# A change to a kernel

A Trainium2 kernel in raw Bass. Each change is traced through the code before it is run; then its result is given, and at the end why.

## The inputs

From the reference program:

~~~python
D_MODEL = 1024
BATCH = 1
SEQ = 512
DEPTH = 1
N_META = 16
SB_BLOCK = 128
PAD = SB_BLOCK - N_META
SB_HEADS = 8
SB_HEAD_DIM = 64
SB_WIDTH = SB_HEADS * SB_HEAD_DIM
DN_HEADS = 8
DN_HEAD_DIM = 64
DN_WIDTH = DN_HEADS * DN_HEAD_DIM
DN_CONV = 4
DN_CHUNK = 64
PEER_HEADS = 8
PEER_N_KEYS = 128
PEER_N_EXPERTS = PEER_N_KEYS * PEER_N_KEYS
PEER_QUERY_DIM = 256
PEER_HALF = PEER_QUERY_DIM // 2
PEER_TOPK = 16
PEER_TOKEN_BLOCK = 256
EPS = 1e-6
IN_SPLITS = [SB_WIDTH, SB_WIDTH, SB_WIDTH, 3 * DN_WIDTH, DN_WIDTH, DN_HEADS, DN_HEADS, D_MODEL, D_MODEL]
IN_COLS = sum(IN_SPLITS)
kernel_name = "hybrid_stickbreak_gdn_peer_block"
_drawn_inputs = setup_inputs
def setup_inputs(seed: int = 0) -> dict:
    key = jax.random.key(seed)
    ks = jax.random.split(key, 20)
    f32 = jnp.float32
    def nrm(k, shape, s):
        return jax.random.normal(k, shape, f32) * s
    dt = jnp.exp(jax.random.uniform(ks[8], (DEPTH, DN_HEADS), f32, np.log(1e-3), np.log(1e-1)))
    return {
        "x": nrm(ks[0], (BATCH, SEQ, D_MODEL), 1.0),
        "meta_tokens": nrm(ks[1], (N_META, D_MODEL), 1.0),
        "norm1_g": 1.0 + nrm(ks[2], (DEPTH, D_MODEL), 0.02),
        "w_in": nrm(ks[3], (DEPTH, D_MODEL, IN_COLS), D_MODEL ** -0.5),
        "sb_q_norm_g": 1.0 + nrm(ks[4], (DEPTH, SB_HEAD_DIM), 0.02),
        "sb_k_norm_g": 1.0 + nrm(ks[5], (DEPTH, SB_HEAD_DIM), 0.02),
        "dn_conv_w": nrm(ks[6], (DEPTH, DN_CONV, 3 * DN_WIDTH), DN_CONV ** -0.5),
        "dn_a_log": jnp.log(jax.random.uniform(ks[7], (DEPTH, DN_HEADS), f32, 1.0, 16.0)),
        "dn_dt_bias": dt + jnp.log(-jnp.expm1(-dt)),
        "dn_out_norm_g": 1.0 + nrm(ks[9], (DEPTH, DN_HEAD_DIM), 0.02),
        "w_sb_out": nrm(ks[10], (DEPTH, SB_WIDTH, D_MODEL), SB_WIDTH ** -0.5),
        "w_dn_out": nrm(ks[11], (DEPTH, DN_WIDTH, D_MODEL), DN_WIDTH ** -0.5),
        "w_o": nrm(ks[12], (DEPTH, D_MODEL, D_MODEL), D_MODEL ** -0.5),
        "norm2_g": 1.0 + nrm(ks[13], (DEPTH, D_MODEL), 0.02),
        "peer_w_q": nrm(ks[14], (DEPTH, D_MODEL, PEER_HEADS * PEER_QUERY_DIM), D_MODEL ** -0.5),
        "peer_sub_keys": nrm(ks[15], (DEPTH, 2, PEER_N_KEYS, PEER_HALF), PEER_HALF ** -0.5),
        "peer_u": nrm(ks[16], (DEPTH, PEER_N_EXPERTS, D_MODEL), D_MODEL ** -0.5),
        "peer_v": nrm(ks[17], (DEPTH, PEER_N_EXPERTS, D_MODEL), 0.5),
    }
def setup_inputs(seed=0):
    import zlib
    import numpy as np
    out = dict(_drawn_inputs(seed))
    spreads = {}
    factors = {'sb_q_norm_g': 4.344, 'sb_k_norm_g': 4.16, 'dn_out_norm_g': 2.833}
    for name, (base, spread) in spreads.items():
        noise = np.random.default_rng([zlib.crc32(name.encode()), seed]).standard_normal(out[name].shape)
        drawn = base * np.exp(spread * noise) if base else spread * noise
        out[name] = __import__('jax').numpy.asarray(drawn.astype(out[name].dtype))
    for name, factor in factors.items():
        out[name] = (out[name] * factor).astype(out[name].dtype)
    return out
~~~

## The kernel

This version passes the check below. Parts that the changes do not touch are left out, as marked.

~~~python
import itertools
import math
from contextlib import ExitStack
import concourse.bass as bass
from concourse import mybir
ALU = mybir.AluOpType
ACT = mybir.ActivationFunctionType
F32 = mybir.dt.float32
F32R = mybir.dt.float32r
F16 = mybir.dt.float16
U32 = mybir.dt.uint32
AX_X = mybir.AxisListType.X
P = 128
D = 1024
DC = D // P
META = 16
SEQ = 512
TOK = META + SEQ
NT = SEQ // P
HEADS = 8
HD = 64
PAIRS = HEADS // 2
EPS = 1e-6
KEYS = 128
TOPK = 16
HK = HEADS * TOPK
# ... lines 27 to 34 left out
class Turn:
    def __init__(self, eng, sem):
        self.eng, self.sem, self.base, self.count = eng, sem, 0, 0
    def __call__(self, instruction):
        self.count += 1
        instruction.then_inc(self.sem, 1)
    def wait(self):
        self.eng.wait_ge(self.sem, self.base + self.count)
# ... lines 43 to 45 left out
def products(nc, out, stationary, moving, first, last):
    (sh, sl), (mh, ml) = stationary, moving
    nc.tensor.matmul(out, sh, mh, start=first, stop=False)
    nc.tensor.matmul(out, sh, ml, start=False, stop=False)
    return nc.tensor.matmul(out, sl, mh, start=False, stop=last)
def constants(nc, ctx, c):
# ... lines 52 to 58 stand in the diff
    c["gains"] = sb(ctx, "gains", [P, DC])
    c["small"] = sb(ctx, "small", [P, 28])
    c["conv_w"] = sb(ctx, "conv_w", [P, 3, PAIRS, 4])
FRONT_RING = 3
MID = TOK // 2
# ... lines 64 to 78 left out
CHUNKS = chunk_list()
# ... lines 80 to 95 left out
A_OFF = {4: 0, 3: 128, 2: 384, 1: 768, 0: 1280}
# ... lines 97 to 99 left out
class Plan:
    def __init__(self):
# ... lines 102 to 106 left out
        self.steps, self.split, self.take = {}, {}, {}
# ... lines 108 to 110 left out
        for at, (i, name, count) in enumerate(order):
            if name == "end":
                count = 8 * len(CHUNKS)
            while count and j < quota[i]:
# ... lines 115 to 119 left out
                k, count = k + n, count - n
# ... lines 121 to 132 left out
def front(nc, c, ap, gates_dram, mixed_dram):
    with ExitStack() as own:
        sb = lambda name, shape, dt=F32: c["sb"](own, name, shape, dt)
        sem = lambda name: own.enter_context(nc.semaphore(name))
        def in_place(name, low_name, shape):
            with ExitStack() as raw:
                whole = c["sb"](raw, name, shape)
            return whole, sb(low_name, shape, F32R)
        c["levels"] = sb("levels", [P, LEVELS, P])
        xh = sb("xh", [P, DC, TOK], F32R)
        x, xl = in_place("x", "xl", [P, DC, TOK])
        ring_h = sb("ring_h", [P, FRONT_RING, DC, P], F32R)
        ring, ring_l = in_place("ring", "ring_l", [P, FRONT_RING, DC, P])
# ... lines 146 to 184 left out
        ml = sb("level_mt", [P, 2, NT + 1, 2, P])
# ... lines 186 to 202 left out
        S = {name: sem(name) for name in names}
# ... lines 204 to 376 left out
        def _(act):
# ... lines 378 to 424 left out
            for i in range(PAIRS):
# ... lines 426 to 488 left out
                for u, (unit, a) in enumerate(UNITS):
# ... lines 490 to 497 left out
                    elif unit == "z":
                        e, kb = ATT[a]
                        r, q0 = tile_rows(kb), first_query(kb)
                        part = az[0:r, a % 2, q0:]
# ... lines 502 to 535 left out
        def _(dve):
            turn = Turn(dve, dve_steps)
# ... lines 538 to 565 left out
            def convolve(i, ws):
                done = {}
# ... lines 568 to 584 left out
            for k in range(DC):
                dve.wait_ge(S["x_hi"], k + 1)
                dve.wait_ge(S["squared"], k + 1)
                inc(nc.vector.scalar_tensor_tensor(out=xl[:, k, :], in0=x[:, k, :], scalar=c["gains"][:, k:k + 1],
                                                   in1=xh[:, k, :].bitcast(F32), op0=ALU.mult, op1=ALU.subtract), "x_lo")
                dve.wait_ge(S["v_hi"], k + 1)
# ... lines 591 to 597 stand in the diff
            dve.wait_ge(S["norm_roots"], 1)
            for t, n in enumerate((1, 2, 3, 4, 0)):
# ... lines 600 to 735 left out
                    inc(nc.vector.tensor_tensor(xx[0:r, n, :, 1, 0:r], both(c["ident"][0:r, 0:r], 2),
                                                ml[0:r, 0, n, :, 0:r], ALU.subtract), "xt_ready")
# ... lines 738 to 795 left out
        def _(pe):
# ... lines 797 to 856 left out
            for i in range(PAIRS):
# ... lines 858 to 895 left out
                    nc.tensor.transpose(bank[:, 4, (n - 1) * P:n * P], kq[:, n, 0, :], c["ident"][:, :])
                    nc.tensor.transpose(bank[:, 2, (n - 1) * P:n * P], act_[:, 2, lo:hi], c["ident"][:, :])
                nc.tensor.transpose(bank[0:META, 5, 0:P], kq[:, 0, 0, 0:META], c["ident"][:, :])
                inc(nc.tensor.transpose(bank[0:META, 5, P:2 * P], act_[:, 2, 0:META], c["ident"][:, :]), "transposed")
# ... lines 900 to 920 left out
                for u, (unit, a) in enumerate(UNITS):
# ... lines 922 to 950 left out
                    elif unit == "z":
# ... lines 952 to 958 left out
                        inc(mm(bank[0:r, a % 2, q0:], kn[half(e), lo:hi], qn[half(e), q0:], start=True, stop=False,
                               skip_group_check=True), "z_scores")
# ... lines 961 to 1003 left out
                for n in range(NT + 1):
                    r = tile_rows(n)
                    if n:
# ... lines 1007 to 1010 left out
                        inc(mm(bank[:, v_bank(n), 0:P], wt[:, n, :], state[:, n, :], start=False, stop=True,
                               skip_group_check=True), "v_new_ready")
                        mm(bank[:, 1, (n - 1) * P:n * P], state[:, n, :], qd[:, n, :], start=True, stop=False,
                           skip_group_check=True)
# ... lines 1015 to 1030 left out
                            inc(last, "o_ready")
                    fill("chain", n, 1)
# ... lines 1033 to 1049 stand in the diff
    N = KEYS
    u_rows, v_dram = ap["peer_u_rows"], ap["peer_v"]
    with ExitStack() as own:
# ... lines 1053 to 1060 stand in the diff
            with ExitStack() as raw_rows:
                mixer_out = c["sb"](raw_rows, "mixer_out", [P, DC, SEQ])
            ol, oh = (c["sb"](one, name, [P, DC, SEQ], F32R) for name in ("ol", "oh"))
            mh_, ml_ = (c["sb"](one, name, [P, DC, SEQ], F32R) for name in ("mixed_hi", "mixed_lo"))
        shared = sb("shared", [P, 2 * HALF_ROWS])
        with ExitStack() as two:
            gates = c["sb"](two, "gates", [P, 2, 2, SEQ])
            parts = c["sb"](two, "gated_parts", [P, 2, 2, SEQ])
            x = c["sb"](two, "x_rows", [P, 2, SEQ])
            sq, sq_sum = c["sb"](two, "h_squares", [P, 2, SEQ]), c["sb"](two, "h_square_sum", [P, SEQ])
# ... lines 1071 to 1087 stand in the diff
            nonlocal at
            size = math.prod(shape)
# ... lines 1090 to 1098 left out
        top = carve([HEADS, TOPK])
        rankf = carve([2, HEADS, TOPK])
# ... lines 1101 to 1116 stand in the diff
        gate_loaded = [sem(f"gate_loaded{k}") for k in range(2)]
        x_loaded = [sem(f"x_again{k}") for k in range(2)]
# ... lines 1119 to 1126 stand in the diff
        def _(sp):
            def load(s):
                r = s % R
                place = raw[:, r, :].rearrange("p (c i) -> p c i", i=P)
                if s >= V:
                    source, place = v_dram[s - V], raw[:, r, :]
                elif s >= U:
                    source = ap["peer_u"][s - U]
                elif s >= QUERY:
                    source = ap["w_q"][s - QUERY]
                else:
                    source = ap["w_mixers"][s] if s < OUT else ap["w_o"][s - OUT]
                sp.dma_start(place, source).then_inc(loaded[r], 16)
            def load_next(s):
                sp.wait_ge(S["lo_done"], s + 1)
                load(s + R)
            def store_acts(j):
# ... lines 1144 to 1152 stand in the diff
                    sp.wait_ge(S["w_lo_done"], j - R + 1)
                sp.wait_ge(acts_stored[r], 16 * (j // R + 1))
                sp.dma_start(acts_in[:, r, :], acts_dram[j]).then_inc(w_loaded[r], 16)
                sp.dma_start(gates_in[:, r, :], gates_dram[j]).then_inc(w_loaded[r], 16)
            load(0)
            for k in range(DC):
                sp.dma_start(mixer_out[:, k, :], mixed[k]).then_inc(mixed_loaded[k], 16)
                if k % 4 == 3:
                    load(k // 4 + 1)
            load(3)
# ... lines 1163 to 1169 stand in the diff
                if j == N:
                    for b in range(2):
                        sp.wait_ge(rows_stored[b], 16 * STORES[b])
                    for w in range(R):
# ... lines 1174 to 1181 stand in the diff
                load_w(j + R)
            for m in range(DC):
                sp.wait_ge(S["y_added"], m + 1)
                sp.dma_start(out[m], h[:, m, :]).then_inc(S["out_stored"], 16)
            sp.wait_ge(S["out_stored"], 16 * DC)
        @block.scalar
        def _(act):
            def hi(s):
                act.wait_ge(loaded[s % R], 16 * (s // R + 1))
                if s >= R:
                    act.wait_ge(S["chunk_used"], s - R + 1)
                nc.scalar.activation(wh[:, s % R, :], raw[:, s % R, :], ACT.Copy).then_inc(S["hi_done"], 1)
            def mixed_row(k):
                act.wait_ge(mixed_loaded[k], 16)
                nc.scalar.activation(oh[:, k, :], mixer_out[:, k, :], ACT.Copy).then_inc(S["mixed_hi"], 1)
            def mix_row(m):
                act.wait_ge(S["mix_ready"], m + 1)
                nc.scalar.activation(mh_[:, m, :], parts[:, m % 2, 0, :], ACT.Copy).then_inc(S["mix_hi"], 1)
            def square(m):
# ... lines 1201 to 1203 left out
                nc.scalar.activation(sq[:, m % 2, :] if m else sq_sum[:, :], h[:, m, :],
                                     ACT.Square).then_inc(S["h_squared"], 1)
# ... lines 1206 to 1212 stand in the diff
                                     ACT.Copy).then_inc(S["score_stored"], 1)
            def gelu(j):
                act.wait_ge(S["chunk_used"], U + j + 1)
                if j >= R:
                    act.wait_ge(acts_stored[j % R], 16 * (j // R))
                nc.scalar.activation(acts[:, j % R, :], ps[:, 6 + j % 2, 0:MANY], ACT.Gelu).then_inc(S["gelu_done"], 1)
            def exponents(i):
# ... lines 1220 to 1226 stand in the diff
                        act.wait_ge(rows_stored[b % 2], 16 * (b // 2))
                    t0 = n * GATE_TOKENS + g * 4
                    nc.scalar.activation(rows[b % 2][:, :, t0:t0 + 4].rearrange("p j t -> p t j"),
                                         ps[:, 4 + g, :].rearrange("p (t j) -> p t j", j=KEYS), ACT.Copy,
# ... lines 1231 to 1236 stand in the diff
            hi(0)
            for k in range(DC):
# ... lines 1239 to 1254 left out
            nc.scalar.activation(rstd[:, :], ps[:, 0, :], ACT.Ln, bias=c["eps"][:, :],
                                 scale=1.0 / D).then_inc(S["root_log"], 1)
# ... lines 1257 to 1259 left out
            for q in range(2 * HEADS):
                hi(QUERY + q + 3)
                if q >= 2:
                    store_scores(q - 2)
                if q < DC:
# ... lines 1265 to 1272 stand in the diff
                if s >= 3:
                    hi(U + s)
                if s < PAIRS_A and s % ROUTE_CHUNKS == ROUTE_CHUNKS - 3:
# ... lines 1276 to 1278 left out
                if s >= 3:
                    gelu(s - 3)
                    if 0 <= s - 3 - PAIRS_A < PAIRS_B:
                        move(s - 3 - PAIRS_A)
            for j in range(N):
                if j + 3 < N:
# ... lines 1285 to 1304 stand in the diff
                for g in range(2):
                    pool.dma_start(gates[:, m % 2, g, :], mix_gates[m + g * DC]).then_inc(gate_loaded[m % 2], 16)
            for m in range(DC):
                if m >= 2:
# ... lines 1309 to 1330 stand in the diff
            def low(s):
                dve.wait_ge(S["hi_done"], s + 1)
                v.tensor_tensor(wl[:, s % R, :], raw[:, s % R, :], wh[:, s % R, :].bitcast(F32),
                                ALU.subtract).then_inc(S["lo_done"], 1)
            def mixed_row(k):
                dve.wait_ge(S["mixed_hi"], k + 1)
                v.tensor_tensor(ol[:, k, :], mixer_out[:, k, :], oh[:, k, :].bitcast(F32),
                                ALU.subtract).then_inc(S["mixed_lo"], 1)
# ... lines 1339 to 1351 left out
            def residual(m):
# ... lines 1353 to 1359 left out
                v.scalar_tensor_tensor(out=ol[:, m, :], in0=h[:, m, :], scalar=gain2(m), in1=oh[:, m, :].bitcast(F32),
                                       op0=ALU.mult, op1=ALU.subtract).then_inc(S["hg_lo"], 1)
            def sum_squares(m):
# ... lines 1363 to 1365 left out
                v.tensor_tensor(sq_sum[:, :], sq_sum[:, :], sq[:, m % 2, :], ALU.add).then_inc(S["h_summed"], 1)
            def norm_row(k):
# ... lines 1368 to 1370 left out
                v.scalar_tensor_tensor(out=normed[:, k % 2, :], in0=h[:, k, :], scalar=gain2(k), in1=rstd[:, :],
# ... lines 1372 to 1378 stand in the diff
                if q >= 2:
                    dve.wait_ge(S["scored"], q - 1)
                v.tensor_tensor(query[:, q % 2, :], ps[:, 2 + q % 2, :], rstd[:, :], ALU.mult).then_inc(S["query_ready"], 1)
            ahead = itertools.chain([None] * 3, range(3, N))
            def low_next():
                j = next(ahead)
                if j is not None:
                    low(U + j)
            count = 0
# ... lines 1388 to 1392 left out
            def best(values, found, index, lo8, middle, end):
# ... lines 1394 to 1400 left out
                if lo8 == 0:
                    end()
                    for x, o in zip(values, found):
                        last = v.match_replace(x, o[:, 0:8], x, -3.0e38)
                    step(last)
# ... lines 1406 to 1415 stand in the diff
                halves = [(hh, k) for hh in range(HEADS) for k in range(2)]
                s = scores[:, i, :, :]
                low_next()
# ... lines 1419 to 1424 left out
                grid = [P, HEADS, TOPK, TOPK]
# ... lines 1426 to 1453 left out
                for k in range(2):
                    v.tensor_reduce(picked[:, k, :].rearrange("p (h k) -> p h k", k=TOPK), square(match[:, k, :, :]),
                                    AX_X, ALU.add)
                low_next()
# ... lines 1458 to 1509 stand in the diff
                if k == 3:
# ... lines 1511 to 1532 left out
            low_next()
# ... lines 1534 to 1539 stand in the diff
            low(V)
# ... lines 1541 to 1545 left out
            for j in range(N):
                if j + 2 < N:
# ... lines 1548 to 1561 stand in the diff
                dve.wait_ge(S["y_done"], m + 1)
                v.tensor_tensor(h[:, m, :], h[:, m, :], ps[:, m, :], ALU.add).then_inc(S["y_added"], 1)
        @block.tensor
        def _(pe):
            def split_weights(s):
                return lambda k: tuple(part[:, s % R, k * P:(k + 1) * P] for part in (wh, wl))
            def mix(m):
                w = split_weights(MIX + m)
                pe.wait_ge(S["lo_done"], MIX + m + 1)
# ... lines 1571 to 1588 left out
            def project_query(q):
# ... lines 1590 to 1604 left out
                last.then_inc(S["chunk_used"], 1)
            def score(q):
# ... lines 1607 to 1609 left out
                for t in range(NT):
                    last = nc.tensor.matmul(ps[:, 4 + q % 2, t * P:(t + 1) * P], query[:, q % 2, t * P:(t + 1) * P],
                                            keys[:, q % 2, :], start=True, stop=True)
# ... lines 1613 to 1633 stand in the diff
                for k in range(3):
                    last = nc.tensor.transpose(ps[:, k, i * P:(i + 1) * P], picked[:, k, :], c["ident"][:, :])
# ... lines 1636 to 1651 stand in the diff
                pe.wait_ge(S["w_lo_done"], j + 1)
                for m in range(DC):
                    if j == 0 and m == 4:
                        pe.wait_ge(S["gates_moved"], 2 * PAIRS_B)
                    if j == 0 and m == 6:
                        pe.wait_ge(S["gelu_done"], N)
                    cols = slice(m * P, (m + 1) * P)
                    last = products(nc, ps[:, m, FEW:], (wh[:, j % R, cols], wl[:, j % R, cols]),
# ... lines 1660 to 1669 stand in the diff
            for m in range(DC):
# ... lines 1671 to 1681 left out
            for j in range(N):
# ... lines 1683 to 1685 left out
                if PAIRS_A <= j < PAIRS_A + PAIRS_B:
                    gates(j - PAIRS_A)
            for j in range(N):
                outputs(j)
# ... lines 1690 to 1696 stand in the diff
        c["dma_sem"] = lambda name: ctx.enter_context(nc.semaphore(name))
        constants(nc, ctx, c)
# ... lines 1699 to 1701 left out
def clear_semaphores(nc):
    numbers = sorted(nc.released_uncleared_semaphores)
    with nc.Block() as block:
        @block.gpsimd
        def _(pool):
            first = 0
            for k, number in enumerate(numbers):
                if k + 1 == len(numbers) or numbers[k + 1] != number + 1:
                    pool.sem_clear(range(numbers[first], number + 1))
                    first = k + 1
def layouts(inputs):
# ... lines 1713 to 1715 left out
    def chunks(m):
        rows, cols = m.shape
# ... lines 1718 to 1722 left out
    col = lambda g: np.concatenate([g, g]).reshape(P, 1)
# ... lines 1724 to 1752 left out
~~~

## The check

Each version is built for the chip and then run in the instruction-level simulator with its race detector on. The run must end, and the outputs must be finite and agree with the reference within bounds. A version can fail by a data race, a semaphore race, a deadlock, NaN or inf, wrong values, a read of memory that it has not written, or a refusal by the build. The simulator fills memory that was never written with NaN and refuses most reads of bytes that still belong to an earlier tile.

## Change 1, to the kernel above

~~~diff
--- before.py
+++ after.py
@@ -52,7 +52,7 @@
     sb = c["sb"]
     for name in ("ones", "negones", "ident", "tri", "neglow", "blocks", "strict"):
         c[name] = sb(ctx, name, [P, P])
-    c["iota"] = sb(ctx, "iota", [P, P], F16)
+    c["iota"] = sb(ctx, "iota", [P, 2 * P], F16)
     c["iotaf"] = sb(ctx, "iotaf", [P, TOPK])
     c["iota_int"] = sb(ctx, "iota_int", [P, P], mybir.dt.int32)
     c["eps"] = sb(ctx, "eps", [P, 1])
@@ -591,7 +591,8 @@
                 inc(nc.vector.tensor_tensor(wv_l[:, k, :], wv[:, k, :], wv_h[:, k, :].bitcast(F32), ALU.subtract), "v_lo")
             turn(nc.vector.tensor_scalar(small[:, 16:17], small[:, 16:17], HD ** -0.5, None, ALU.mult))
             dve.wait_ge(S["consts_ready"], 1)
-            turn(nc.vector.tensor_copy(c["iota"][:, :], c["iota_int"][:, :]))
+            turn(nc.vector.tensor_copy(c["iota"][:, :].rearrange("p (k t) -> p k t", t=2), c["iota_int"][:, :].rearrange(
+                "p (k t) -> p k t", t=1).broadcast_to([P, P, 2])))
             turn(nc.vector.tensor_copy(c["iotaf"][:, :], c["iota_int"][:, 0:TOPK]))
             lo(0)
             lo(1)
@@ -1033,17 +1034,25 @@
                 wait("o_squared", 1)
                 inc(mm(bank[:, 3, :], c["blocks"][:, :], sq[:, 0, 0:SEQ], start=True, stop=True), "o_sum")
                 fill("end")
-FEW = 64
-FOLD = P // FEW
-SLOTS = HK // FOLD
+GROUPS = ((0, 64), (64, 32))
+FEW = sum(count for _, count in GROUPS)
+FIRST_OPS = 48
 MANY = SEQ - FEW
 GATE_TOKENS = 8
-ROUTE_CHUNKS = 15
+ROUTE_CHUNKS = 16
 PAIRS_A = NT * ROUTE_CHUNKS
 PAIRS_B = MANY // GATE_TOKENS
 BLOCK = 64
-STORES = [len(range(b, MANY // BLOCK, 2)) for b in range(2)]
+PER_BLOCK = BLOCK // GATE_TOKENS
+BLOCKS = -(-MANY // BLOCK)
+SHIFT = (BLOCKS * BLOCK - MANY) // GATE_TOKENS
+STORED = MANY - BLOCK
+STORES = [len(range(b, BLOCKS - 1, 2)) for b in range(2)]
 HALF_ROWS = KEYS * BLOCK
+ROW_BANKS = (6, 0)
+FOLDS = sum(P // count for _, count in GROUPS)
+SPREADS = 2 * sum(P // count for _, count in GROUPS)
+GELU_AT = (24, 56)
 MIX, OUT, QUERY, U, V = 0, DC, 2 * DC, 4 * DC, 4 * DC + KEYS
 def back(nc, c, ap, mix_gates, mixed, acts_dram, gates_dram, out):
     R = 4
@@ -1053,8 +1062,9 @@
         sb = lambda name, shape, dt=F32: c["sb"](own, name, shape, dt)
         sem = lambda name: own.enter_context(nc.semaphore(name))
         h = sb("h", [P, DC, SEQ])
-        xh, xl = sb("x2h", [P, DC, SEQ], F32R), sb("x2l", [P, DC, SEQ], F32R)
-        rows_x, fold = sb("few_rows", [P, D]), sb("fold", [P, FEW])
+        xh, xl = sb("x2h", [P, DC, MANY], F32R), sb("x2l", [P, DC, MANY], F32R)
+        rows_x = [sb(f"few_rows{g}", [P, D]) for g in range(len(GROUPS))]
+        fold = sb("fold", [P, FEW])
         raw = sb("raw", [P, R, D])
         wh, wl = sb("expert_hi", [P, R, D], F32R), sb("expert_lo", [P, R, D], F32R)
         with ExitStack() as one:
@@ -1071,17 +1081,22 @@
             rstd, normed = c["sb"](two, "rstd2", [P, SEQ]), c["sb"](two, "normed2", [P, 2, SEQ])
             keys, query = c["sb"](two, "keys", [P, 2, KEYS]), c["sb"](two, "query", [P, 2, SEQ])
         acts = sb("gelu", [P, R, MANY])
-        mh, ml = sb("w_hi", [P, 2, MANY], F32R), sb("w_lo", [P, 2, MANY], F32R)
-        which = sb("few_expert", [P, HK], U32)
-        few_gate, few_act = sb("few_gate", [P, HK]), sb("few_act", [P, SLOTS])
-        first, second, high, low16 = (sb(name, [P, 2, GATE_TOKENS, KEYS], F16)
-                                      for name in ("first_hot", "second_hot", "second_hi", "second_lo"))
+        with ExitStack() as first_half:
+            u_ring = c["sb"](first_half, "u_gathered", [P, 2, D])
+        mh, ml = (sb(name, [P, 2, SEQ], F32R)[:, :, 0:MANY] for name in ("w_hi", "w_lo"))
+        with ExitStack() as second_half:
+            few_ring = c["sb"](second_half, "few_gathered", [P, R, D])
+        hots = [sb(name, [P, 2, GATE_TOKENS // 2, KEYS, 2], F16) for name in ("first_hot", "second_hot", "second_hi",
+                                                                             "second_lo")]
+        first, second, high, low16 = hots
+        few_gate, few_act, which = ([sb(f"{name}{g}", [P, count], dt) for g, (_, count) in enumerate(GROUPS)]
+                                    for name, dt in (("few_gate", F32), ("few_act", F32), ("few_expert", U32)))
+        picked_expert, picked_gate = sb("picked_expert", [P, HK], U32), sb("picked_gate", [P, HK])
         idx = sb("half_index", [P, HEADS, 2, TOPK], U32)
         pos = sb("top_position", [P, HEADS, TOPK], U32)
         rank = sb("half_rank", [P, 2, HEADS, TOPK], U32)
         total = sb("gate_total", [P, HEADS])
-        part16 = sb("gate_part", [P, P], F16)
-        rest = sb("gate_rest", [P, SEQ])
+        cols = sb("hot_cols", [P, 4, SEQ], F16)
         scores = shared[:, HALF_ROWS:].rearrange("p (n s k) -> p n s k", n=NT, k=KEYS)
         at = 0
         def carve(shape):
@@ -1101,16 +1116,23 @@
         picked = carve([3, HK])
         whole = shared[:, at:at + P]
         rows = [shared[:, b * HALF_ROWS:(b + 1) * HALF_ROWS].rearrange("p (j t) -> p j t", t=BLOCK) for b in range(2)]
-        acts_in = shared[:, 0:R * MANY].rearrange("p (r t) -> p r t", t=MANY)
-        gates_in = shared[:, R * MANY:2 * R * MANY].rearrange("p (r t) -> p r t", t=MANY)
-        few_ring = shared[:, 8 * SEQ:8 * SEQ + R * D].rearrange("p (r d) -> p r d", d=D)
-        few_y = shared[:, 8 * SEQ + R * D:8 * SEQ + (R + 1) * D]
+        kept = rows[(BLOCKS - 1) % 2]
+        free = (BLOCKS % 2) * HALF_ROWS
+        acts_in = shared[:, free:free + R * MANY].rearrange("p (r t) -> p r t", t=MANY)
+        free += R * MANY
+        gates_in = shared[:, free:free + R * STORED].rearrange("p (r t) -> p r t", t=STORED)
+        free += R * STORED
+        few_y = [shared[:, free + g * D:free + (g + 1) * D] for g in range(len(GROUPS))]
+        few_ops = [(table, g, m) for table in "uv" for g, (_, count) in enumerate(GROUPS) for m in range(count)]
+        few_last = few_ops[FIRST_OPS:]
+        few_done = lambda table, g: few_ops.index((table, g, GROUPS[g][1] - 1)) + 1
         gain2 = lambda k: c["small"][:, 19 + k:20 + k]
         ps = own.enter_context(nc.psum_tensor("psE", [P, 8, 512], F32))
         loaded = [sem(f"raw_loaded{r}") for r in range(R)]
         acts_stored = [sem(f"acts_stored{r}") for r in range(R)]
         rows_stored = [sem(f"rows_stored{b}") for b in range(2)]
         w_loaded = [sem(f"w_loaded{r}") for r in range(R)]
+        u_gathered = [sem(f"u_gathered{r}") for r in range(2)]
         gathered = [sem(f"few_gathered{r}") for r in range(R)]
         few_spread = sem("few_spread")
         mixed_loaded = [sem(f"mixed_loaded{k}") for k in range(DC)]
@@ -1119,8 +1141,8 @@
         keys_loaded = sem("keys_loaded")
         names = """mixed_hi mixed_lo gate_ready gate_used mix_ready mix_hi mix_lo h_ready h_squared h_summed hg_hi hg_lo
             squares_done root_log rooted x_normed x_hi x_lo rows_turned rows_copied folded query_ready scored score_stored
-            few_picked few_dots few_gelu few_weighted few_added hi_done lo_done chunk_used gelu_done route_steps shifted exped picked_ready turned taken hot_ready
-            high_ready low_ready gates_made gates_moved weighted w_hi_done w_lo_done y_done y_added out_stored""".split()
+            few_picked few_used few_gelu few_weighted hi_done lo_done chunk_used gelu_done route_steps shifted exped picked_ready turned taken hot_ready
+            values_ready gates_made gates_moved weighted w_hi_done w_lo_done y_done y_added out_stored""".split()
         S = {n: sem("e_" + n) for n in names}
         block = own.enter_context(nc.Block())
         @block.sync
@@ -1144,9 +1166,10 @@
                 sp.wait_ge(S["gelu_done"], j + 1)
                 sp.dma_start(acts_dram[j], acts[:, j % R, :]).then_inc(acts_stored[j % R], 16)
             def store_rows(b):
-                sp.wait_ge(S["gates_moved"], 2 * (BLOCK // GATE_TOKENS) * (b + 1))
-                sp.dma_start(gates_dram[:, :, b * BLOCK:(b + 1) * BLOCK].rearrange("j i t -> i j t"),
-                             rows[b % 2]).then_inc(rows_stored[b % 2], 16)
+                sp.wait_ge(S["gates_moved"], 2 * (PER_BLOCK * (b + 1) - SHIFT))
+                t0, t1 = max(b * BLOCK - SHIFT * GATE_TOKENS, 0), (b + 1) * BLOCK - SHIFT * GATE_TOKENS
+                sp.dma_start(gates_dram[:, :, t0:t1].rearrange("j i t -> i j t"),
+                             rows[b % 2][:, :, BLOCK - (t1 - t0):]).then_inc(rows_stored[b % 2], 16)
             def load_w(j):
                 r = j % R
                 if j >= R:
@@ -1163,7 +1186,6 @@
             sp.dma_start(keys[:, :, :], ap["keys"]).then_inc(keys_loaded, 16)
             for s in range(U):
                 load_next(s)
-            per = BLOCK // GATE_TOKENS
             for j in range(N + 3):
                 if j < N:
                     load_next(U + j)
@@ -1174,8 +1196,8 @@
                         load_w(w)
                 if j >= 3:
                     store_acts(j - 3)
-                b, rest_of = divmod(j - PAIRS_A - 4, per)
-                if 1 <= b <= MANY // BLOCK and rest_of == 0:
+                b, rest_of = divmod(j - PAIRS_A - 4 + SHIFT, PER_BLOCK)
+                if 1 <= b < BLOCKS and rest_of == 0:
                     store_rows(b - 1)
             for j in range(N - R):
                 load_next(V + j)
@@ -1206,7 +1228,7 @@
                 nc.scalar.activation(oh[:, m, :], h[:, m, :], ACT.Copy, scale=gain2(m)).then_inc(S["hg_hi"], 1)
             def normed_row(k):
                 act.wait_ge(S["x_normed"], k + 1)
-                nc.scalar.activation(xh[:, k, :], normed[:, k % 2, :], ACT.Copy).then_inc(S["x_hi"], 1)
+                nc.scalar.activation(xh[:, k, :], normed[:, k % 2, FEW:], ACT.Copy).then_inc(S["x_hi"], 1)
             def store_scores(q):
                 act.wait_ge(S["scored"], q + 1)
                 nc.scalar.activation(scores[:, :, q, :], ps[:, 4 + q % 2, :].rearrange("p (t k) -> p t k", k=KEYS),
@@ -1220,7 +1242,7 @@
                 act.wait_ge(S["shifted"], i + 1)
                 nc.scalar.activation(picked[:, 2, :], picked[:, 2, :], ACT.Exp).then_inc(S["exped"], 1)
             def move(p):
-                b, n = divmod(p, BLOCK // GATE_TOKENS)
+                b, n = divmod(p + SHIFT, PER_BLOCK)
                 for g in range(2):
                     act.wait_ge(S["gates_made"], 2 * p + g + 1)
                     if b >= 2 and n == 0 and g == 0:
@@ -1231,6 +1253,8 @@
                                          scale=1.0 / 4096).then_inc(S["gates_moved"], 1)
             def split_w(j):
                 act.wait_ge(S["weighted"], j + 1)
+                if j == 0:
+                    act.wait_ge(S["few_used"], FIRST_OPS)
                 if j >= 2:
                     act.wait_ge(S["chunk_used"], V + j - 1)
                 nc.scalar.activation(mh[:, j % 2, :], acts_in[:, j % R, :], ACT.Copy).then_inc(S["w_hi_done"], 1)
@@ -1265,8 +1289,9 @@
                     normed_row(q)
                 if q == DC + 2:
                     act.wait_ge(S["rows_turned"], DC)
-                    nc.scalar.activation(rows_x[:, :], ps[:, 6:8, :].rearrange("p b d -> p (b d)"),
-                                         ACT.Copy).then_inc(S["rows_copied"], 1)
+                    for g, b in enumerate(ROW_BANKS):
+                        nc.scalar.activation(rows_x[g][:, :], ps[:, b:b + 2, :].rearrange("p b d -> p (b d)"),
+                                             ACT.Copy).then_inc(S["rows_copied"], 1)
             for q in (2 * HEADS - 2, 2 * HEADS - 1):
                 store_scores(q)
             for s in range(N + 3):
@@ -1285,20 +1310,25 @@
                     hi(V + j + 3)
                 if j + 1 < N:
                     split_w(j + 1)
-                if j == 60:
-                    act.wait_ge(S["few_dots"], SLOTS)
-                    nc.scalar.activation(few_act[:, :], few_act[:, :], ACT.Gelu).then_inc(S["few_gelu"], 1)
+                if j in GELU_AT:
+                    g = GELU_AT.index(j)
+                    act.wait_ge(S["few_used"], few_done("u", g))
+                    nc.scalar.activation(few_act[g][:, :], few_act[g][:, :], ACT.Gelu).then_inc(S["few_gelu"], 1)
         @block.gpsimd
         def _(pool):
-            rows_of = lambda table, m: (table, bass.IndirectOffsetOnAxis(ap=which[:, m:m + 1], axis=0))
-            def gather(m):
-                table = u_rows if m < SLOTS else v_dram.rearrange("j i d -> (j i) d")
-                if R <= m < SLOTS + R:
-                    pool.wait_ge(S["few_dots"], m - R + 1)
-                elif m >= SLOTS + R:
-                    pool.wait_ge(S["few_added"], m - SLOTS - R + 1)
-                pool.indirect_dma_start(few_ring[:, m % R, :], None,
-                                        *rows_of(table, m % SLOTS)).then_inc(gathered[m % R], 16)
+            def gather(n):
+                table, g, m = few_ops[n]
+                source = u_rows if table == "u" else v_dram.rearrange("j i d -> (j i) d")
+                k = n - FIRST_OPS
+                if k < 0:
+                    ring, slots, landed, ahead = u_ring, 2, u_gathered, n
+                else:
+                    ring, slots, landed, ahead = few_ring, R, gathered, k
+                r = ahead % slots
+                if ahead >= slots:
+                    pool.wait_ge(S["few_used"], n - slots + 1)
+                pool.indirect_dma_start(ring[:, r, :], None, source,
+                                        bass.IndirectOffsetOnAxis(ap=which[g][:, m:m + 1], axis=0)).then_inc(landed[r], 16)
             for m in range(DC):
                 if m >= 2:
                     pool.wait_ge(S["gate_used"], m - 1)
@@ -1309,22 +1339,17 @@
                     pool.wait_ge(S["h_ready"], m - 1)
                 pool.dma_start(x[:, m % 2, :], ap["xT"][m][:, META:]).then_inc(x_loaded[m % 2], 16)
             pool.wait_ge(S["few_picked"], 2)
-            for f in range(1, FOLD):
-                for part in (which, few_gate):
-                    pool.dma_start(part[f * FEW:(f + 1) * FEW, 0:SLOTS],
-                                   part[0:FEW, f * SLOTS:(f + 1) * SLOTS]).then_inc(few_spread, 16)
-            pool.wait_ge(few_spread, 32 * (FOLD - 1))
-            for p in range(PAIRS_B):
-                pool.wait_ge(S["hot_ready"], 2 * p + 1)
-                t0 = FEW + p * GATE_TOKENS
-                part = rest[:, t0:t0 + GATE_TOKENS].rearrange("p (t a) -> p t a", a=1).broadcast_to(
-                    [P, GATE_TOKENS, KEYS])
-                nc.gpsimd.tensor_tensor(low16[:, p % 2, :, :], second[:, p % 2, :, :], part,
-                                        ALU.mult).then_inc(S["low_ready"], 1)
-            for b in range(2):
-                pool.wait_ge(rows_stored[b], 16 * STORES[b])
-            for m in range(2 * SLOTS):
-                gather(m)
+            for g, (t0, count) in enumerate(GROUPS):
+                for f in range(P // count):
+                    for out_, in_ in ((which[g], picked_expert), (few_gate[g], picked_gate)):
+                        pool.dma_start(out_[f * count:(f + 1) * count, :],
+                                       in_[t0:t0 + count, f * count:(f + 1) * count]).then_inc(few_spread, 16)
+            pool.wait_ge(few_spread, 16 * SPREADS)
+            for n in range(FIRST_OPS):
+                gather(n)
+            pool.wait_ge(S["gates_made"], 2 * PAIRS_B)
+            for n in range(FIRST_OPS, len(few_ops)):
+                gather(n)
         @block.vector
         def _(dve):
             v = nc.vector
@@ -1372,7 +1397,7 @@
                                        op0=ALU.mult, op1=ALU.mult).then_inc(S["x_normed"], 1)
             def norm_low(k):
                 dve.wait_ge(S["x_hi"], k + 1)
-                v.tensor_tensor(xl[:, k, :], normed[:, k % 2, :], xh[:, k, :].bitcast(F32),
+                v.tensor_tensor(xl[:, k, :], normed[:, k % 2, FEW:], xh[:, k, :].bitcast(F32),
                                 ALU.subtract).then_inc(S["x_lo"], 1)
             def take_query(q):
                 dve.wait_ge(S["chunk_used"], QUERY + q + 1)
@@ -1406,10 +1431,11 @@
             def take(i):
                 dve.wait_ge(S["turned"], i + 1)
                 tokens = slice(i * P, (i + 1) * P)
-                v.tensor_scalar(part16[:, :], ps[:, 2, tokens], 4096.0, None, ALU.mult)
+                v.tensor_copy(cols[:, 0, tokens], ps[:, 0, tokens])
+                v.tensor_copy(cols[:, 1, tokens], ps[:, 1, tokens])
+                v.tensor_scalar(cols[:, 2, tokens], ps[:, 2, tokens], 4096.0, None, ALU.mult)
                 step(v.tensor_scalar(whole, ps[:, 2, tokens], 4096.0, None, ALU.mult))
-                v.tensor_copy(ps[:, 3, tokens], part16[:, :])
-                v.tensor_tensor(rest[:, tokens], whole, part16[:, :], ALU.subtract).then_inc(S["taken"], 1)
+                v.tensor_tensor(cols[:, 3, tokens], whole, cols[:, 2, tokens], ALU.subtract).then_inc(S["taken"], 1)
                 dve.wait_ge(S["taken"], i + 1)
             def route(i):
                 nothing = lambda: None
@@ -1458,52 +1484,75 @@
                 dve.wait_ge(S["exped"], i + 1)
                 step(v.tensor_reduce(total[:, :], gate, AX_X, ALU.add))
                 low_next()
+                low_next()
                 step(v.reciprocal(total[:, :], total[:, :]))
                 v.tensor_tensor(gate, gate, total[:, :].rearrange("p (h a) -> p h a", a=1).broadcast_to([P, HEADS, TOPK]),
                                 ALU.mult).then_inc(S["picked_ready"], 1)
                 dve.wait_ge(S["picked_ready"], i + 1)
                 if i == 0:
-                    v.scalar_tensor_tensor(out=which[:, :], in0=picked[:, 1, :], scalar=float(KEYS), in1=picked[:, 0, :],
+                    v.scalar_tensor_tensor(out=picked_expert[:, :], in0=picked[:, 1, :], scalar=float(KEYS), in1=picked[:, 0, :],
                                            op0=ALU.mult, op1=ALU.add).then_inc(S["few_picked"], 1)
-                    v.tensor_copy(few_gate[:, :], picked[:, 2, :]).then_inc(S["few_picked"], 1)
+                    v.tensor_copy(picked_gate[:, :], picked[:, 2, :]).then_inc(S["few_picked"], 1)
                     dve.wait_ge(S["few_picked"], 2)
-            def few_dot(m):
-                dve.wait_ge(gathered[m % R], 16 * (m // R + 1))
-                v.scalar_tensor_tensor(out=few_ring[:, m % R, :], in0=few_ring[:, m % R, :], scalar=1.0, in1=rows_x[:, :],
-                                       op0=ALU.mult, op1=ALU.mult, accum_out=few_act[:, m:m + 1]).then_inc(S["few_dots"], 1)
-            def few_weigh():
-                dve.wait_ge(S["few_gelu"], 1)
-                v.tensor_tensor(few_act[:, :], few_act[:, :], few_gate[:, 0:SLOTS], ALU.mult).then_inc(S["few_weighted"], 1)
-            def few_add(m):
-                dve.wait_ge(gathered[m % R], 16 * ((SLOTS + m) // R + 1))
+            def few_dot(n, ring, r):
+                _, g, m = few_ops[n]
+                v.scalar_tensor_tensor(out=ring[:, r, :], in0=ring[:, r, :], scalar=1.0, in1=rows_x[g][:, :], op0=ALU.mult,
+                                       op1=ALU.mult, accum_out=few_act[g][:, m:m + 1]).then_inc(S["few_used"], 1)
+            def few_add(n, ring, r):
+                _, g, m = few_ops[n]
+                share = few_act[g][:, m:m + 1]
                 if m == 0:
-                    dve.wait_ge(S["few_weighted"], 1)
-                    last = v.tensor_scalar(few_y, few_ring[:, 0, :], few_act[:, 0:1], None, ALU.mult)
+                    dve.wait_ge(S["few_weighted"], g + 1)
+                    last = v.tensor_scalar(few_y[g], ring[:, r, :], share, None, ALU.mult)
                 else:
-                    dve.wait_ge(S["few_added"], m)
-                    last = v.scalar_tensor_tensor(out=few_y, in0=few_ring[:, m % R, :], scalar=few_act[:, m:m + 1],
-                                                  in1=few_y, op0=ALU.mult, op1=ALU.add)
-                last.then_inc(S["few_added"], 1)
+                    dve.wait_ge(S["few_used"], n)
+                    last = v.scalar_tensor_tensor(out=few_y[g], in0=ring[:, r, :], scalar=share, in1=few_y[g], op0=ALU.mult,
+                                                  op1=ALU.add)
+                last.then_inc(S["few_used"], 1)
+            def few_first(n):
+                dve.wait_ge(u_gathered[n % 2], 16 * (n // 2 + 1))
+                few_dot(n, u_ring, n % 2)
+            def few_next(k):
+                dve.wait_ge(gathered[k % R], 16 * (k // R + 1))
+                (few_dot if few_last[k][0] == "u" else few_add)(FIRST_OPS + k, few_ring, k % R)
+            def few_weigh(g):
+                dve.wait_ge(S["few_gelu"], g + 1)
+                v.tensor_tensor(few_act[g][:, :], few_act[g][:, :], few_gate[g][:, :],
+                                ALU.mult).then_inc(S["few_weighted"], 1)
             def one_hot(p):
                 if p >= 2:
                     dve.wait_ge(S["gates_made"], 2 * (p - 1))
                 tokens = slice(FEW + p * GATE_TOKENS, FEW + (p + 1) * GATE_TOKENS)
-                grid = [P, GATE_TOKENS, KEYS]
-                keys = c["iota"][:, :].rearrange("p (a k) -> p a k", a=1).broadcast_to(grid)
-                col = lambda k: ps[:, k, tokens].rearrange("p (t a) -> p t a", a=1).broadcast_to(grid)
-                v.tensor_tensor(second[:, p % 2, :, :], keys, col(1), ALU.is_equal).then_inc(S["hot_ready"], 1)
-                v.tensor_tensor(first[:, p % 2, :, :], keys, col(0), ALU.is_equal).then_inc(S["hot_ready"], 1)
+                grid = [P, GATE_TOKENS // 2, KEYS, 2]
+                keys = c["iota"][:, :].rearrange("p (a k t) -> p a k t", a=1, t=2).broadcast_to(grid)
+                col = lambda k: cols[:, k, tokens].rearrange("p (a b t) -> p a b t", b=1, t=2).broadcast_to(grid)
+                v.tensor_tensor(second[:, p % 2, :, :, :], keys, col(1), ALU.is_equal).then_inc(S["hot_ready"], 1)
+                v.tensor_tensor(first[:, p % 2, :, :, :], keys, col(0), ALU.is_equal).then_inc(S["hot_ready"], 1)
                 dve.wait_ge(S["hot_ready"], 2 * p + 1)
-                v.tensor_tensor(high[:, p % 2, :, :], second[:, p % 2, :, :], col(3), ALU.mult).then_inc(S["high_ready"], 1)
+                v.tensor_tensor(high[:, p % 2, :, :, :], second[:, p % 2, :, :, :], col(2), ALU.mult)
+                v.tensor_tensor(low16[:, p % 2, :, :, :], second[:, p % 2, :, :, :], col(3),
+                                ALU.mult).then_inc(S["values_ready"], 1)
             def weigh(j):
                 dve.wait_ge(w_loaded[j % R], 32 * (j // R + 1))
-                v.tensor_tensor(acts_in[:, j % R, :], acts_in[:, j % R, :], gates_in[:, j % R, :],
-                                ALU.mult).then_inc(S["weighted"], 1)
+                if j == 0:
+                    dve.wait_ge(S["gates_moved"], 2 * PAIRS_B)
+                for part, gate_part in ((acts_in[:, j % R, 0:STORED], gates_in[:, j % R, :]),
+                                        (acts_in[:, j % R, STORED:], kept[:, j, :])):
+                    last = v.tensor_tensor(part, part, gate_part, ALU.mult)
+                last.then_inc(S["weighted"], 1)
             def low_w(j):
                 dve.wait_ge(S["w_hi_done"], j + 1)
                 v.tensor_tensor(ml[:, j % 2, :], acts_in[:, j % R, :], mh[:, j % 2, :].bitcast(F32),
                                 ALU.subtract).then_inc(S["w_lo_done"], 1)
-            v.tensor_tensor(fold[:, :], c["ident"][:, 0:FEW], c["ident"][:, P - FEW:], ALU.add).then_inc(S["folded"], 1)
+            done = 0
+            for t0, count in GROUPS:
+                v.tensor_copy(fold[:, t0:t0 + count], c["ident"][:, 0:count]).then_inc(S["folded"], 1)
+                for f in range(1, P // count):
+                    done += 1
+                    dve.wait_ge(S["folded"], done)
+                    v.tensor_tensor(fold[:, t0:t0 + count], fold[:, t0:t0 + count],
+                                    c["ident"][:, f * count:(f + 1) * count], ALU.add).then_inc(S["folded"], 1)
+                done += 1
             low(0)
             for k in range(DC):
                 mixed_row(k)
@@ -1534,6 +1583,8 @@
             take(NT - 1)
             for p in range(PAIRS_B):
                 one_hot(p)
+                if 2 <= p < 2 + FIRST_OPS:
+                    few_first(p - 2)
                 low_next()
             for j in ahead:
                 low(U + j)
@@ -1548,14 +1599,10 @@
                     weigh(j + 2)
                 if j + 3 < N:
                     low(V + j + 3)
-                if j <= 56:
-                    few_dot(j + j // 8)
-                    if j % 8 == 7:
-                        few_dot(j + j // 8 + 1)
-                elif j == 62:
-                    few_weigh()
-                elif j >= N - SLOTS:
-                    few_add(j - N + SLOTS)
+                if j - 2 in GELU_AT:
+                    few_weigh(GELU_AT.index(j - 2))
+                for k in range(j * len(few_last) // N, (j + 1) * len(few_last) // N):
+                    few_next(k)
                 if j + 1 < N:
                     low_w(j + 1)
             for m in range(DC):
@@ -1613,21 +1660,23 @@
                 last.then_inc(S["scored"], 1)
             def turn_rows(k):
                 pe.wait_ge(S["x_normed"], k + 1)
-                for f in range(FOLD):
-                    last = nc.tensor.matmul(ps[f * FEW:(f + 1) * FEW, 6 + k // 4, (k % 4) * P:(k % 4 + 1) * P],
-                                            normed[:, k % 2, 0:FEW], c["ident"][:, :], start=True, stop=True)
+                for (t0, count), b in zip(GROUPS, ROW_BANKS):
+                    for f in range(P // count):
+                        last = nc.tensor.matmul(
+                            ps[f * count:(f + 1) * count, b + k // 4, (k % 4) * P:(k % 4 + 1) * P],
+                            normed[:, k % 2, t0:t0 + count], c["ident"][:, :], start=True, stop=True)
                 last.then_inc(S["rows_turned"], 1)
             def activations(j):
                 pe.wait_ge(S["lo_done"], U + j + 1)
                 if j == 0:
                     pe.wait_ge(S["x_lo"], DC)
-                    pe.wait_ge(S["rows_copied"], 1)
+                    pe.wait_ge(S["rows_copied"], len(GROUPS))
                 if j >= 2:
                     pe.wait_ge(S["gelu_done"], j - 1)
                 for k in range(DC):
                     cols = slice(k * P, (k + 1) * P)
                     last = products(nc, ps[:, 6 + j % 2, 0:MANY], (wh[:, j % R, cols], wl[:, j % R, cols]),
-                                    (xh[:, k, FEW:], xl[:, k, FEW:]), k == 0, k == DC - 1)
+                                    (xh[:, k, :], xl[:, k, :]), k == 0, k == DC - 1)
                 last.then_inc(S["chunk_used"], 1)
             def turn(i):
                 pe.wait_ge(S["picked_ready"], i + 1)
@@ -1636,16 +1685,16 @@
                 last.then_inc(S["turned"], 1)
             def gates(p):
                 pe.wait_ge(S["hot_ready"], 2 * p + 2)
-                pe.wait_ge(S["high_ready"], p + 1)
-                pe.wait_ge(S["low_ready"], p + 1)
+                pe.wait_ge(S["values_ready"], p + 1)
                 for g in range(2):
                     if p >= 1:
                         pe.wait_ge(S["gates_moved"], 2 * p - 1 + g)
                     for q in range(4):
                         t = g * 4 + q
                         o = ps[:, 4 + g, q * KEYS:(q + 1) * KEYS]
-                        nc.tensor.matmul(o, first[:, p % 2, t, :], high[:, p % 2, t, :], start=True, stop=False)
-                        last = nc.tensor.matmul(o, first[:, p % 2, t, :], low16[:, p % 2, t, :], start=False, stop=True)
+                        of = lambda hot: hot[:, p % 2, t // 2, :, t % 2]
+                        nc.tensor.matmul(o, of(first), of(high), start=True, stop=False)
+                        last = nc.tensor.matmul(o, of(first), of(low16), start=False, stop=True)
                     last.then_inc(S["gates_made"], 1)
             def outputs(j):
                 pe.wait_ge(S["lo_done"], V + j + 1)
@@ -1660,10 +1709,11 @@
                                     (mh[:, j % 2, :], ml[:, j % 2, :]), j == 0, j == N - 1)
                     if j == N - 1:
                         if m == 0:
-                            pe.wait_ge(S["folded"], 1)
-                            pe.wait_ge(S["few_added"], SLOTS)
-                        last = nc.tensor.matmul(ps[:, m, 0:FEW], few_y[:, m * P:(m + 1) * P], fold[:, :], start=False,
-                                                stop=True, skip_group_check=True)
+                            pe.wait_ge(S["folded"], FOLDS)
+                            pe.wait_ge(S["few_used"], len(few_ops))
+                        for g, (t0, count) in enumerate(GROUPS):
+                            last = nc.tensor.matmul(ps[:, m, t0:t0 + count], few_y[g][:, m * P:(m + 1) * P],
+                                                    fold[:, t0:t0 + count], start=False, stop=True, skip_group_check=True)
                         last.then_inc(S["y_done"], 1)
                 if j < N - 1:
                     last.then_inc(S["chunk_used"], 1)
@@ -1690,7 +1740,7 @@
 def build(nc, ap, out):
     gates = nc.dram_tensor("mix_gates", (2 * DC, P, SEQ), F32).ap()
     mixed = nc.dram_tensor("mixed_heads", (DC, P, SEQ), F32).ap()
-    gate_rows = nc.dram_tensor("expert_gates", (KEYS, KEYS, MANY), F32).ap()
+    gate_rows = nc.dram_tensor("expert_gates", (KEYS, KEYS, STORED), F32).ap()
     acts = nc.dram_tensor("expert_acts", (KEYS, KEYS, MANY), F32).ap()
     with ExitStack() as ctx:
         c = {"sb": lambda own, name, shape, dt=F32: own.enter_context(nc.sbuf_tensor(name, shape, dt))}
~~~

### Trace

1. Diff in order.
 - `iota` becomes [P, 256], each index doubled.
 - New constants: FEW=96, MANY=416, ROUTE_CHUNKS=16, PAIRS_A=64, PAIRS_B=52, BLOCKS=7, SHIFT=4, STORED=352, STORES=[3,3], FOLDS=6, SPREADS=12.
 - `xh`, `xl` narrow to 416; `rows_x`, `few_y`, `few_act`, `few_gate` and `which` exist per group.
 - `u_ring` lies under `mh`/`ml`, `few_ring` under the four hot arrays; `cols` replaces PSUM and `rest`.
 - `kept` holds the last block in `shared`; `acts_in`, `gates_in`, `few_y` move.
 - `few_used` and `values_ready` replace four semaphores; `store_rows` and `move` are shifted.
 - `turn_rows` also uses banks 0 and 1; `low16` moves to VectorE; one more `low_next()`; `few_first`/`few_next` are scheduled; the final fold runs per group.

2. Space in back, bytes per partition.
 - `h` 16384, `xh`+`xl` 26624, `rows_x` 8192, `fold` 384, `raw` 16384, `wh`+`wl` 32768: 100736. `shared` adds 65536: 166272.
 - Tail: `acts` 6656, `mh`+`ml` 8192, hots 16384, few arrays 1152, picked 1024, idx/pos/rank/total 2592, `cols` 4096: 40096. Sum 206368.
 - Printed constants are about 5040, giving about 211400. The Trainium skill's SBUF page gives about 208 KiB usable, 212992. Growth is 1536, and the sum fits by about 1.5 KiB. Left-out allocations are not counted.

3. Do the aliases cover exactly their hosts?
 - `u_ring` is 2·1024·4 = 8192; `mh` and `ml` are 2·512·4 each, also 8192.
 - `few_ring` is 16384; each hot is 2·4·128·2·2 = 4096, four of them 16384.
 - The first `mh` write sits behind `act.wait_ge(S["few_used"], FIRST_OPS)`, 48 dots. `ml` is written after `w_hi_done`.
 - The first `few_ring` gather sits behind `gates_made >= 104`, which follows `values_ready` and so VectorE's reads of `second`.

4. The tail also covers the `two` tensors: `picked_expert` and `idx` fall on `normed`, `keys` and `query`. Routing consumes scores that ScalarE stores after `scored`, so PE's reads of those operands are over. The exact wait is left out. The spreads follow `few_picked`.

5. Row turning. Group 0 writes halves of banks 6 and 7; group 1 writes partitions 0, 32, 64, 96 of banks 0 and 1, legal output starts. Can bank 0 still be under the `Ln` read? `x_normed` needs `rstd`, hence the root chain. ScalarE copies after `rows_turned >= 8`, with two increments. PE waits for `rows_copied` 2 in `activations(0)`, before bank 6 or a `turn` to bank 0 is written. Queries use banks 2-3, scores 4-5.

6. Spreads: 2 folds and 4 folds, two arrays each, 12 DMAs, wait 192. Widths are 64 and 32, equal to 128/2 and 128/4, so every slot is covered. Tokens 64-95 are in routing tile 0.

7. `take`: the copies into `cols` 0, 1 and 2 precede the `step`, whose wait covers them; `cols` 3 then reads `whole` and `cols` 2, and `taken` is waited for. One-hot APs are [P,4,128,2]: iota element 2k+t is k, and column element 2a+t is token 2a+t. PE reads `[t // 2, :, t % 2]`, the same token. `low16` reads `second` after hot_ready 2p+1. Slot reuse waits for gates_made 2(p-1), pair p-2.

8. Does the extra `low_next()` exhaust or stall the chain? The iterator has 128 items; routing takes 64 if the left-out calls match the old 15 per route, gates 52, the rest follow. ScalarE reaches `exponents(0)` at s=13, needing `hi(U+13)`, hence activations(9), hence the tenth call. One call followed the exped wait before, two now, so the count ahead of it is unchanged and, as no further call lies after `picked_ready`, is 14. The full placement is left out; no printed cycle appears.

9. Block moves. p=0 gives b=0, n=4, columns 32 up; p=3 ends block 0; p=12 starts b=2 and waits rows_stored[0] 16; p=44 starts b=6 and waits 48 (stores 0, 2, 4). SyncE issues store b-1 at j=64+8b: 72, ..., 112. Store 0 waits gates_moved 8, reached by move(3) at s=70. DRAM ranges are 0-32, 32-96, ..., 288-352. No wait points forward.

10. Block 6 is `rows[0]`, `kept`. `free` is 8192; `acts_in` takes 1664, `gates_in` 1408, `few_y` 2048 floats: 5120 of 8192. Loads wait for both stored counts at 48. `weigh(0)` waits gates_moved 104, and columns 352-415 multiply `kept[:, j, :]`, matching the token order. `few_y` writes follow `w_loaded`, hence the stores.

11. Few operations: 64+32+64+32 = 192; 48 run at p=2..49. `u_ring` gather n waits few_used n-1, so op n-2 is finished. `few_ring` gather n waits n-3, so op n-4 is finished. Both keep one gather per slot semaphore. The last phase has 144 over 128 trips: by j=14 16 are done, satisfying gelu 0 at j=24; 48 are done by j=42, satisfying gelu 1 at j=56. Weights come at j=26 and 58; the first add of group 0 is at j=42, that of group 1 at j=99. `few_dot` needs `rows_x`, which ScalarE wrote before later `hi_done` increments that VectorE waited for.

12. Fold counts: copy, add (2), then copy and three adds (6), with waits 1, 3, 4, 5. The final matmuls have start=False on columns 0:64 and 64:96. The Trainium skill's PSUM page says the `first_mm` write at j=0 clears bits over the whole bank, so these overwrite cleared disjoint columns; later writes set bits only in columns 96 up. PE waits few_used 192 and folded 6.

13. Other operands: `cols` 3 in fp16 stores a residue of a value up to 4096, below 2 in size, so its rounding is tiny. `mh` slices of 416 match the moving width and `ps[:, m, FEW:]`. GpSimd touches no PSUM.

14. Weighing: no fault is established. The riskiest new access is the gather into `few_ring` over the hot arrays, closed by `pool.wait_ge(S["gates_made"], 2 * PAIRS_B)`; next is `mh` over `u_ring`, closed by the `FIRST_OPS` wait. Residual risk lies in tight space and in the left-out routing calls. The forecast is a pass.

Verdict before the run: it passes the check (chance of passing: 83 in 100).

### Result

The version deadlocked.

~~~text
DeadlockException: Deadlock detected!
simulate(): machine quiescent with 18 timeline(s) still parked — deadlock:
  core 0 I-10180: parked on SemWait { wait: SyncWait { sync_type: semaphore, id: 197, ant_name: Some("e_few_picked"), wait_mode: sem_ge_imm, wait_value: Some(2), wait_reg: None }, receive_overhead_ns: 8 }
  core 0 I-11276: parked on SemWait { wait: SyncWait { sync_type: semaphore, id: 189, ant_name: Some("e_route_steps"), wait_mode: sem_ge_imm, wait_value: Some(33), wait_reg: None }, receive_overhead_ns: 7 }
  core 0 I-14953: parked on SemWait { wait: SyncWait { sync_type: semaphore, id: 192, ant_name: Some("e_lo_done"), wait_mode: sem_ge_imm, wait_value: Some(36), wait_reg: None }, receive_overhead_ns: 12 }
[cut]
~~~

## Trying a fix

The printed part of the cut message shows three waits: GpSimd on `few_picked` 2, VectorE on `route_steps` 33, and TensorE in `activations(3)` on `lo_done` 36, which is U+3+1 with U=32. VectorE's function sets `count = 0`, likely the counter that the left-out `step` raises and waits for. The added `for t0, count in GROUPS:` runs in that same function after `count = 0` and leaves it at 32, the second group's size. The first routing `step` then likely waits for 33 when only one increment exists, so neither `few_picked` nor `low(U + 3)` arrives. The repair must leave that counter alone. Renaming the fold loop's variable does so at the source; resetting `count` would only patch over the collision. The other printed `count` loops bind it in other functions.

~~~diff
--- before.py
+++ after.py
@@ -1546,11 +1546,11 @@
                                 ALU.subtract).then_inc(S["w_lo_done"], 1)
             done = 0
-            for t0, count in GROUPS:
-                v.tensor_copy(fold[:, t0:t0 + count], c["ident"][:, 0:count]).then_inc(S["folded"], 1)
-                for f in range(1, P // count):
+            for t0, width in GROUPS:
+                v.tensor_copy(fold[:, t0:t0 + width], c["ident"][:, 0:width]).then_inc(S["folded"], 1)
+                for f in range(1, P // width):
                     done += 1
                     dve.wait_ge(S["folded"], done)
-                    v.tensor_tensor(fold[:, t0:t0 + count], fold[:, t0:t0 + count],
-                                    c["ident"][:, f * count:(f + 1) * count], ALU.add).then_inc(S["folded"], 1)
+                    v.tensor_tensor(fold[:, t0:t0 + width], fold[:, t0:t0 + width],
+                                    c["ident"][:, f * width:(f + 1) * width], ALU.add).then_inc(S["folded"], 1)
                 done += 1
             low(0)
~~~

With the loop variable named `width`, `count` stays 0 until the first `step`, which then waits for 1. Routing proceeds, `few_picked` reaches 2 and the low parts continue. The patch adds no instruction, semaphore or byte, and the fold still makes six increments. The remaining risk is a fault that the early stop hid: the sixteen calls of `low_next` per route, the new aliases or the shifted stores. Recounting the printed waits finds none, so a pass is likely. Chance of passing: 88 in 100.

The patched version passed the check.

The run confirms that a distinct loop name ends the deadlock and that nothing else in the change fails the check; the patched version was not run on a chip. The patch cures the fault: it emits the same fold instructions, adds no wait and gives up no part of the change. The try guessed at the left-out body of `step`, and the pass bears that guess out. No other printed place needs the same mending.

## Why change 1 failed

The rule is Python scoping and comes from the code: a `for` loop rebinds its names in the function that holds it, and helper closures see the last value. Before the change the fold was a single `v.tensor_tensor` with no loop, so nothing printed between `count = 0` and the first `route` touched the counter. The wrong wait value is built into the program and nothing printed raises the semaphore further, so a chip would hang too (not run).

The trace in hindsight. Step 12 missed the fault: it counted the `folded` increments and waits correctly but took the loop as instructions only. It did not ask what `for t0, count in GROUPS:` does to the Python name afterwards. The printed `count = 0` in the same `_(dve)` body, shortly before `best` with its `step(last)`, and the semaphore name `route_steps` were enough to raise that question before the run.

Step 8 looked for a stall in the wrong place, at how many `low_next()` calls precede the exped wait. VectorE parks earlier, likely at its first routing step.

Step 11 has two wrong trips. The `few_last` index 48 is taken at j=43, not 42, and index 112 at j=100, not 99. Neither changes that step's ordering result. Step 14's forecast of a pass is false, because of what step 12 left out; the two accesses that it names as riskiest passed in the patched version.

To carry over. When a change adds a loop or an assignment to an engine body, at any depth outside its nested functions, compare the names that it binds with the Python counters of that body which helper closures turn into semaphore wait values. The instructions that a loop emits can be right while the last value of its variable shifts the later waits.
